# A change to a kernel

A Trainium2 kernel in raw Bass. Each change is traced through the code before it is run; then its result is given, and at the end why.

## The inputs

From the reference program:

~~~python
D_MODEL = 1024
BATCH = 1
SEQ = 256
DEPTH = 2
MEM_LEN = 256
EPS = 1e-6
SB_HEADS = 8
SB_HEAD_DIM = 64
SB_WIDTH = SB_HEADS * SB_HEAD_DIM
SB_BLOCK = 128
GLA_HEADS = 4
GLA_DK = 64
GLA_DV = 128
GLA_KW = GLA_HEADS * GLA_DK
GLA_VW = GLA_HEADS * GLA_DV
GLA_GATE_RANK = 16
GLA_GATE_TAU = 16.0
GLA_CHUNK = 64
CA_HEADS = 4
CA_HEAD_DIM = 128
CA_WIDTH = CA_HEADS * CA_HEAD_DIM
N_BRANCH = 3
IN_SPLITS = (SB_WIDTH, SB_WIDTH, SB_WIDTH, GLA_KW, GLA_KW, GLA_VW, GLA_GATE_RANK, GLA_VW, CA_WIDTH, N_BRANCH * D_MODEL)
IN_WIDTH = 3 * SB_WIDTH + 2 * GLA_KW + 2 * GLA_VW + GLA_GATE_RANK + CA_WIDTH + N_BRANCH * D_MODEL
D_FF = 2816
N_EXPERTS = 8
TOP_K = 2
D_FF_EXPERT = 3584
N_DENSE = (DEPTH + 1) // 2
N_MOE = DEPTH // 2
kernel_name = 'hybrid_sb_gla_memxattn_moe_trunk'
_drawn_inputs = setup_inputs
def setup_inputs(seed: int = 0) -> dict:
    key = jax.random.key(seed)
    ks = jax.random.split(key, 24)
    f32 = jnp.float32
    L = DEPTH
    def nrm(k, shape, fan_in):
        return jax.random.normal(k, shape, f32) * (fan_in ** -0.5)
    def gain(k, shape):
        return 1.0 + 0.1 * jax.random.normal(k, shape, f32)
    return {
        'x': jax.random.normal(ks[0], (BATCH, SEQ, D_MODEL), f32),
        'mem': jax.random.normal(ks[1], (BATCH, MEM_LEN, D_MODEL), f32),
        'mix_norm_g': gain(ks[2], (L, D_MODEL)),
        'w_in': nrm(ks[3], (L, D_MODEL, IN_WIDTH), D_MODEL),
        'sb_q_g': gain(ks[4], (L, SB_HEAD_DIM)),
        'sb_k_g': gain(ks[5], (L, SB_HEAD_DIM)),
        'gla_a_up': nrm(ks[6], (L, GLA_GATE_RANK, GLA_KW), GLA_GATE_RANK),
        'gla_a_b': 0.1 * jax.random.normal(ks[7], (L, GLA_KW), f32),
        'gla_o_g': gain(ks[8], (L, GLA_DV)),
        'ca_q_g': gain(ks[9], (L, CA_HEAD_DIM)),
        'ca_k_g': gain(ks[10], (L, CA_HEAD_DIM)),
        'mem_norm_g': gain(ks[11], (L, D_MODEL)),
        'w_mem_kv': nrm(ks[12], (L, D_MODEL, 2 * CA_WIDTH), D_MODEL),
        'w_br_sb': nrm(ks[13], (L, SB_WIDTH, D_MODEL), SB_WIDTH),
        'w_br_gla': nrm(ks[14], (L, GLA_VW, D_MODEL), GLA_VW),
        'w_br_ca': nrm(ks[15], (L, CA_WIDTH, D_MODEL), CA_WIDTH),
        'w_out': nrm(ks[16], (L, D_MODEL, D_MODEL), D_MODEL),
        'ffn_norm_g': gain(ks[17], (L, D_MODEL)),
        'ff_w_gate_up': nrm(ks[18], (N_DENSE, D_MODEL, 2 * D_FF), D_MODEL),
        'ff_w_down': nrm(ks[19], (N_DENSE, D_FF, D_MODEL), D_FF),
        'moe_w_router': nrm(ks[20], (N_MOE, D_MODEL, N_EXPERTS), D_MODEL),
        'moe_w_gate_up': nrm(ks[21], (N_MOE, N_EXPERTS, D_MODEL, 2 * D_FF_EXPERT), D_MODEL),
        'moe_w_down': nrm(ks[22], (N_MOE, N_EXPERTS, D_FF_EXPERT, D_MODEL), D_FF_EXPERT),
    }
def setup_inputs(seed=0):
    import zlib
    import numpy as np
    out = dict(_drawn_inputs(seed))
    spreads = {}
    factors = {'ca_q_g': 2.844}
    for name, (base, spread) in spreads.items():
        noise = np.random.default_rng([zlib.crc32(name.encode()), seed]).standard_normal(out[name].shape)
        drawn = base * np.exp(spread * noise) if base else spread * noise
        out[name] = __import__('jax').numpy.asarray(drawn.astype(out[name].dtype))
    for name, factor in factors.items():
        out[name] = (out[name] * factor).astype(out[name].dtype)
    return out
~~~

## The kernel

This version passes the check below. Parts that the changes do not touch are left out, as marked.

~~~python
from contextlib import ExitStack
import concourse.bass as bass
from concourse import mybir
F32 = mybir.dt.float32
F32R = mybir.dt.float32r
I32 = mybir.dt.int32
U32 = mybir.dt.uint32
ALU = mybir.AluOpType
ACT = mybir.ActivationFunctionType
AX = mybir.AxisListType
P = 128
SEQ, DM, MEM = 256, 1024, 256
NT = SEQ // P
KT = DM // P
LAYERS = 2
EPS = 1e-6
BW = 512
SB_HEADS, SB_DH = 8, 64
GLA_HEADS, GLA_DK, GLA_DV, GLA_CHUNK, GATE_RANK, GATE_TAU = 4, 64, 128, 64, 16, 16.0
CA_HEADS, CA_DH = 4, 128
BRANCHES = 3
D_FF, EXPERTS, D_EXP = 2816, 8, 3584
# ... lines 23 to 28 left out
RAW, SPLIT = 5, 5
AHEAD = SPLIT - 1
CA_DELAY = 6
# ... lines 32 to 38 stand in the diff
STEP = [(c, min(DM, D_EXP - c)) for c in range(0, D_EXP, DM)]
STEPS = len(STEP)
GU = [KT * w // EXP_SLAB for _, w in STEP]
DN = [w // P * DM // EXP_SLAB for _, w in STEP]
# ... lines 43 to 49 stand in the diff
SLOTS = EXPERTS + OVER
TURNS = 4
BIAS = 32
GAINS = 16 * LAYERS * 9
class Product:
    def __init__(self, name, layer, kind, lhs, slabs, width, banks, taker):
# ... lines 56 to 60 left out
        elif name == "ff_down":
# ... lines 62 to 68 left out
def product_table(w_in, w_mem_kv, w_br, w_out, ff_gu, ff_down, w_router):
# ... lines 70 to 72 left out
        p.first = sum(len(q.slabs) for q in table)
        p.end = p.first + len(slabs)
        p.before = [q for q in table if q.banks & banks][-3:]
# ... lines 76 to 80 left out
    def cols(name, layer, w, c, width, lhs, taker, pair=None):
# ... lines 82 to 116 left out
def trunk(nc, x_in, mem_in, mix_norm_g, w_in, sb_q_g, sb_k_g, gla_a_up, gla_a_b, gla_o_g, ca_q_g,
# ... lines 118 to 122 left out
    PRE = len(flat)
# ... lines 124 to 126 left out
    with ExitStack() as ctx:
        def sb(name, shape, dt=F32):
            return ctx.enter_context(nc.sbuf_tensor(name, shape, dt))
        def sem(name):
            return ctx.enter_context(nc.semaphore(name))
# ... lines 132 to 137 left out
        half = sb("half", [P, 16])
# ... lines 139 to 145 left out
        slot_i = sb("slot_i", [1, 1 + EXPERTS + OVER], I32)
        topu = sb("topu", [P, NT, EXPERTS], U32)
        token_of = sb("token_of", [P, 1], I32)
        with ExitStack() as trunk_only:
            def early(name, shape, dt=F32):
                return trunk_only.enter_context(nc.sbuf_tensor(name, shape, dt))
# ... lines 152 to 169 left out
            xt0 = early("xt0", [P, 2, KT, SEQ], F32R)
            r1 = early("r1", [P, 8192], F32R)
            a_up = early("a_up", [BIAS + 1, LAYERS, GLA_HEADS * GLA_DK])
        exp_raw_a = sb("exp_raw_a", [P, 10, EXP_SLAB])
        hs = sb("hs", [P, DM])
        exp_hi = sb("exp_hi", [P, EXP_RING, EXP_SLAB], F32R)
# ... lines 176 to 182 stand in the diff
        hts_end = sb("hts_end", [P, 2, HT_END, P], F32R)
        sel = sb("sel", [P, NT, P])
        selT = sb("selT", [P, SEQ], F32R)
        small = sb("small", [P, 1024])
        fold = sb("fold", [P, P], F32R)
        ysp = hts[:, :, :, :].rearrange("p s k c -> p s (k c)")
        xt1 = r1[:, 0:4096].rearrange("p (s k t) -> p s k t", s=2, k=KT)
# ... lines 190 to 220 left out
        E = EXPERTS
# ... lines 222 to 230 left out
        count, key, rank, cap, few = (sm(240 + 8 * i, E) for i in range(5))
# ... lines 232 to 235 left out
        pa = ctx.enter_context(nc.psum_tensor("pa", [P, 4 * BW], F32))
        ps = ctx.enter_context(nc.psum_tensor("ps", [P, 4 * BW], F32))
        raw_ready = [sem(f"raw_ready{i}") for i in range(RAW)]
        hi_ready, lo_ready, slab_used = sem("hi_ready"), sem("lo_ready"), sem("slab_used")
        taken = {"act": sem("act_took"), "dve": sem("dve_took"), "rows": sem("tile_took")}
        tile_done = sem("tile_done")
        side_ready, side_free = sem("side_ready"), sem("side_free")
        first_tile = [sem("mem_tile0_loaded"), sem("mem_tile1_loaded")]
        mem_reloaded = sem("mem_reloaded")
        x_loaded, gain_loaded, gains_loaded = (sem(n) for n in (
            "x_loaded", "gain_loaded", "gains_loaded"))
        consts = sem("consts")
        norm_sq, norm_ms, norm_rs, norm_done = (sem(f"norm_{n}") for n in ("sq", "ms", "rs", "done"))
        turn_ready, turn_hi, turn_lo = sem("turn_ready"), sem("turn_hi"), sem("turn_lo")
        head_ms, head_rs, head_scaled, head_done = (sem(f"head_{n}") for n in (
            "ms", "rs", "scaled", "done"))
        sb_sp, sb_uu, sb_um, sb_min, sb_exp, sb_wm, sb_hi = (sem(f"sb_{n}") for n in (
            "softplus", "u", "u_masked", "arg", "weight", "weight_masked", "hi"))
        gla_lg, gla_la, gla_exp, gla_dec, gla_sc, gla_zero, gla_mask, gla_state, \
            gla_o, gla_scaled, gla_hi = (sem(f"gla_{n}") for n in (
                "lg", "la", "exp", "dec", "scores", "zero", "masked", "states", "o",
                "scaled", "hi"))
        ca_max, ca_exp, ca_scaled, ca_pt, ca_ptv, ca_hi = (sem(f"ca_{n}") for n in (
            "max", "exp", "scaled", "pT_act", "pT_dve", "hi"))
        branch_lo = sem("branch_lo")
        merge_step = sem("merge_step")
        ff_h, ff_hi, ff_lo = (sem(f"ff_{n}") for n in ("h", "hi", "lo"))
        act_step, dve_step, pool_step = sem("act_step"), sem("dve_step"), sem("pool_step")
        r_const, r_assign, r_wd, r_table = (sem(f"route_{n}") for n in (
            "consts", "assigned", "weights", "table"))
        h_stored = sem("h_stored")
# ... lines 267 to 274 stand in the diff
        more_ready = [sem(f"more_ready{i}") for i in range(EXP_RAW)]
        def raw_slot(j):
            return w_raw[:, j % RAW, :]
        exp_slots = [exp_raw_a[:, n, :] for n in range(7)] + [exp_raw_b[:, 3, :]] \
            + [exp_raw_a[:, n, :] for n in (8, 9, 7)] + [exp_raw_b[:, n, :] for n in (1, 2, 0)]
        W_RAW_SLOT, GATES_SLOT, XT_SLOT, HN_SLOT = 8, 10, 11, 13
        assert len(exp_slots) == EXP_RAW
# ... lines 282 to 287 left out
        def in_order(side_work, product, alone):
            waiting = []
            def side():
                while waiting:
                    try:
                        next(waiting[0][1])
# ... lines 294 to 296 left out
            def finish(name=None):
                while waiting and (name is None or any(n == name for n, _ in waiting)):
                    side()
            alone["start"]()
            for p in table:
# ... lines 302 to 313 left out
                elif p is last_down:
                    waiting.append(("memory", alone["memory"](p.layer + 1)))
# ... lines 316 to 373 left out
        def _(sp):
            for t in range(NT):
                sp.dma_start(hn[:, t, :], memory_in[:, t, :]).then_inc(first_tile[t], 16)
            for s, src in enumerate(flat):
                if s == 2:
                    sp.dma_start(xs[:, :, :], tokens).then_inc(x_loaded, 16)
                if s >= RAW:
                    sp.wait_ge(lo_ready, s - RAW + 1)
                dst = raw_slot(s)[:, 0:sizes[s]]
# ... lines 383 to 395 stand in the diff
                        sp.wait_ge(norm_done, NT * (3 * LAYERS))
                    if j == XT_SLOT:
                        sp.wait_ge(slab_used, PRE)
                    if j == HN_SLOT:
                        sp.wait_ge(gathered, 1)
                        sp.wait_ge(h_stored, 16)
                    dst = exp_slots[j % EXP_RAW].rearrange("p (k n) -> p k n", k=n)
                    sp.dma_start(dst, src).then_inc(more_ready[j % EXP_RAW], 16)
                    j += 1
                def cols(c, w):
                    n = EXP_SLAB // w
                    for k in range(0, KT, n):
                        load(gate_up[bass.ds(e, 1), :, k:k + n, c:c + w]
                             .rearrange("e p k n -> p (e k) n"), n)
                def rows(s):
                    c, w = STEP[s]
                    n = EXP_SLAB // DM
                    for k in range(c // P, (c + w) // P, n):
                        load(down[bass.ds(e, 1), :, k:k + n, :].rearrange("e p k n -> p (e k) n"),
                             n)
                for s, (c, w) in enumerate(STEP):
                    cols(c, w)
                    cols(D_EXP + c, w)
                    if s > 0:
# ... lines 420 to 431 stand in the diff
            sp.wait_ge(stored, NT * 16)
        @block.gpsimd
        def _(pool):
# ... lines 435 to 623 left out
            slots = pool.value_load(slot_i[0:1, 0:1], min_val=EXPERTS, max_val=SLOTS)
# ... lines 625 to 627 left out
        def _(act):
# ... lines 629 to 634 left out
            def split(s):
                act.wait_ge(raw_ready[s % RAW], 16 * (s // RAW + 1))
                if s >= SPLIT:
                    act.wait_ge(slab_used, s - SPLIT + 1)
                n = sizes[s]
                act.activation(w_hi[:, s % SPLIT, 0:n], raw_slot(s)[:, 0:n], ACT.Copy)\
                    .then_inc(hi_ready, 1)
# ... lines 642 to 657 left out
            def turned(dst, banks, t):
# ... lines 659 to 661 left out
                act.activation(dst[:, 0, :, t * P:(t + 1) * P],
                               banks[:, t * DM:(t + 1) * DM].rearrange("p (k t) -> p k t", k=KT),
                               ACT.Copy).then_inc(turn_hi, 1)
# ... lines 665 to 691 left out
            def ffn_norm(l):
                last = l == LAYERS - 1
# ... lines 694 to 708 left out
            def bank(p, t):
# ... lines 710 to 713 left out
            def product(p, side, finish):
# ... lines 715 to 720 left out
                act.wait_ge(slab_used, p.end)
# ... lines 722 to 760 left out
            def sb_work(l):
                for c in range(SB_HEADS // 2):
# ... lines 763 to 778 left out
                    act.activation(ot[0][:, 0, c, :], ps[:, 0:SEQ], ACT.Copy).then_inc(sb_hi, 1)
                    yield
            def gla_work(l):
# ... lines 782 to 809 left out
                for par in range(2):
                    src = ps[:, par * BW:(par + 1) * BW].rearrange("p (b t d) -> p t b d", b=2, t=NT)
# ... lines 812 to 819 left out
                for t in range(NT):
                    act.activation(ot[1][:, 0, :, t * P:(t + 1) * P],
                                   ps[:, t * BW:(t + 1) * BW].rearrange("p (h t) -> p h t", h=4),
                                   ACT.Copy, scale=head_gains[:, l, 2:3]).then_inc(gla_hi, 1)
                yield
            def ca_work(l):
# ... lines 826 to 840 left out
                act.activation(pT[:, 0, :, :].rearrange("p h t -> p (h t)"), ps[:, 0:2 * BW],
                               ACT.Copy).then_inc(ca_pt, 1)
# ... lines 843 to 845 left out
                act.activation(ot[0][:, 0, :, :].rearrange("p h t -> p (h t)"), ps[:, 0:2 * BW],
                               ACT.Copy).then_inc(ca_hi, 1)
                yield
            blocks = 0
            def ff_work(width, k0):
# ... lines 851 to 854 left out
                for t in range(NT):
                    act.activation(ht[:, 0, k0:k0 + n, t * P:(t + 1) * P],
                                   ps[:, t * BW:t * BW + width].rearrange("p (k t) -> p k t", k=n),
                                   ACT.Copy).then_inc(ff_hi, 1)
                yield
            def side_work(p):
                l = p.layer
                for name in side_names(p):
                    yield name, (head_work() if name == "head" else sb_work(l) if name == "sb"
                                 else gla_work(l) if name == "gla" else ca_work(l) if name == "ca"
                                 else ff_work(p.width, hidden_tile(p)))
            in_order(side_work, product, {"start": start, "memory": memory, "x_norm": x_norm,
                                          "x_turn": x_turn, "ffn_tokens": ffn_norm})
# ... lines 868 to 892 stand in the diff
                at = i * EXP_SLABS
                used = 0
                def uses(n):
# ... lines 896 to 902 stand in the diff
                    act.wait_ge(low_folded, folds + (2 * s + up))
                    act.activation(low_part[:, 0:w], pa[:, up * DM:up * DM + w], ACT.Copy)\
                        .then_inc(low_ready, 1)
                def silu(s):
                    w = STEP[s][1]
                    if few:
                        act.wait_ge(low_folded, folds + (2 * s + 1))
                    else:
                        act.wait_ge(slab_used, at + (PRE + used))
                    act.activation(hs[:, 0:w], pa[:, 0:w], ACT.Silu).then_inc(e_silu, 1)
                def hidden_hi(s):
                    act.wait_ge(e_turned, i * STEPS + (s + 1))
                    dst, src = (hts, ps[:, DM:2 * DM]) if s < STEPS - 1 else \
                        (hts_end, pa[:, BW:2 * BW])
                    w = FEW if few else P
                    act.activation(dst[:, 0, :, 0:w],
                                   src.rearrange("p (k c) -> p k c", c=P)[:, :, 0:w], ACT.Copy)\
                        .then_inc(e_hi, 1)
                def choice_hi():
# ... lines 922 to 928 stand in the diff
                    half = GU[s] // 2
                    uses(GU[s])
                    if few:
                        low(s, 0)
                        if s > 1:
                            hidden_hi(s - 1)
                        uses(half)
                        if s == 1:
                            hidden_hi(s - 1)
                        silu(s)
                        uses(half)
                        low(s, 1)
                    else:
                        if s > 0:
                            hidden_hi(s - 1)
                        silu(s)
                        uses(GU[s])
                    if s == 0:
                        choice_hi()
                    elif s < STEPS - 1:
                        uses(DN[s - 1])
# ... lines 950 to 960 stand in the diff
            act.wait_ge(r_table, 1)
            slots = act.value_load(slot_i[0:1, 0:1], min_val=EXPERTS, max_val=SLOTS)
            with act.Fori(1, 7, 2) as i:
                expert(i, False, True)
                expert(i + 1, True, False, i * STEPS)
            with act.Fori(7, slots) as i:
                expert(i, False, False)
            act.wait_ge(slab_used, slots * EXP_SLABS + PRE)
            for c in range(0, DM, BW):
                act.activation(ysp[:, 0, c:c + BW], ps[:, c:c + BW], ACT.Copy).then_inc(y_hi, 1)
        @block.vector
        def _(dve):
# ... lines 973 to 979 left out
            def splits_until(n):
                nonlocal done
                while done < min(n, PRE):
                    s, w = done, sizes[done]
                    dve.wait_ge(hi_ready, s + 1)
                    dve.tensor_tensor(w_lo[:, s % SPLIT, 0:w], raw_slot(s)[:, 0:w],
                                      w_hi[:, s % SPLIT, 0:w].bitcast(F32), ALU.subtract)\
                        .then_inc(lo_ready, 1)
# ... lines 988 to 1051 left out
            def ffn_norm(l):
                last = l == LAYERS - 1
# ... lines 1054 to 1069 left out
            def take(p, t):
# ... lines 1071 to 1074 left out
                else:
                    dve.wait_ge(slab_used, p.end)
# ... lines 1077 to 1094 left out
            def product(p, side, finish):
# ... lines 1096 to 1102 left out
                dve.wait_ge(slab_used, p.end)
# ... lines 1104 to 1116 left out
                elif p.name == "router":
                    at = min(p.banks) * BW
                    dve.tensor_copy(logitT, pa[0:E, at:at + SEQ]).then_inc(taken["dve"], 1)
# ... lines 1120 to 1185 left out
            def gla_work(l):
                visit()
                dve.wait_ge(gla_lg, l + 1)
                dve.scalar_tensor_tensor(out=la.rearrange("p a b -> p (a b)"), in0=ps[:, 0:BW],
                                         scalar=0.0, in1=lg.rearrange("p a b -> p (a b)"),
                                         op0=ALU.min, op1=ALU.subtract).then_inc(gla_la, 1)
# ... lines 1192 to 1201 left out
                for t in range(NT):
                    v = ps[:, t * BW:(t + 1) * BW].rearrange("p (a b t) -> p a b t", a=2, b=2)
                    cols = slice(t * P, (t + 1) * P)
# ... lines 1205 to 1212 left out
                for c in range(3):
# ... lines 1214 to 1218 left out
                    last = (c + 1) * GLA_CHUNK - 1
# ... lines 1220 to 1244 left out
                for t in range(NT):
                    cols = slice(t * P, (t + 1) * P)
# ... lines 1247 to 1290 left out
            def ff_work(width, k0):
# ... lines 1292 to 1295 left out
                for t in range(NT):
                    cols = slice(t * P, (t + 1) * P)
# ... lines 1298 to 1322 left out
            link(dve.tensor_tensor(pick2, every, topi[:, :, 1:2].broadcast_to([P, NT, E]),
                                   ALU.is_equal))
# ... lines 1325 to 1339 stand in the diff
                                          .rearrange("p (t e) -> p t e", t=NT), scalar=1.0,
                                          in1=assign, op0=ALU.add, op1=ALU.mult))
            for t in range(NT):
# ... lines 1343 to 1356 stand in the diff
                dve.sem_inc(low_folded, STEPS)
                dve.sem_inc(low_ready, STEPS)
                link(dve.memset(ozero, 0.0))
# ... lines 1360 to 1365 stand in the diff
                pairs = [P, E, E]
# ... lines 1367 to 1372 stand in the diff
                link(dve.tensor_scalar(cap, few, float(FEW - CAP), float(CAP), ALU.mult, ALU.add))
                link(dve.tensor_tensor(over, count, cap, ALU.is_gt))
                link(dve.tensor_tensor_scan(oidx, over, ozero, 0.0, ALU.add, ALU.add))
# ... lines 1376 to 1381 stand in the diff
                                       order.unsqueeze(2).broadcast_to(three), ALU.is_equal))
                link(dve.tensor_tensor(spare, spare, over.unsqueeze(1).broadcast_to(three), ALU.mult))
                link(dve.tensor_tensor(mtmp, mk, iota_e.unsqueeze(1).broadcast_to(every_slot),
# ... lines 1385 to 1390 stand in the diff
                link(dve.tensor_tensor(w2, w1, wd, ALU.mult))
                link(dve.tensor_tensor(pick1, pick1, w1.unsqueeze(2).broadcast_to([P, NT, E]),
                                       ALU.mult))
# ... lines 1394 to 1399 stand in the diff
                for t in range(NT):
                    link(dve.tensor_tensor(mtmp, mk, pos[:, t:t + 1, :].broadcast_to(every_slot),
                                           ALU.mult))
                    link(dve.tensor_reduce(slot_pos[:, t, 0:SLOTS], mtmp, AX.X, ALU.add))
                    link(dve.tensor_tensor(slot_pos[:, t, E:SLOTS], slot_pos[:, t, E:SLOTS], base,
                                           ALU.subtract))
# ... lines 1406 to 1411 stand in the diff
                                  ALU.subtract).then_inc(y_lo, 1)
            def add_slot(i):
                for t in range(NT):
                    dve.wait_ge(scattered, i * NT + (t + 1))
                    q = (1 - t) * DM
                    dve.scalar_tensor_tensor(out=xs[:, t, :], in0=ps[:, q:q + DM],
                                             scalar=slot_comb[:, t, bass.ds(i, 1)],
                                             in1=xs[:, t, :], op0=ALU.mult, op1=ALU.add)\
                        .then_inc(added, 1)
            def expert(i, few, next_few, folds=0):
                nonlocal j
                at = i * EXP_SLABS
                used = 0
                def uses(n):
# ... lines 1426 to 1432 stand in the diff
                        dve.wait_ge(low_folded, folds + (2 * s + 2))
                    else:
                        dve.wait_ge(slab_used, at + (PRE + used))
                    dve.wait_ge(e_silu, i * STEPS + (s + 1))
                    dve.tensor_tensor(hs[:, 0:w], pa[:, DM:DM + w], hs[:, 0:w], ALU.mult)\
                        .then_inc(e_h, 1)
                def hidden_lo(s):
                    dve.wait_ge(e_hi, i * STEPS + (s + 1))
                    dst, src = (hts, ps[:, DM:2 * DM]) if s < STEPS - 1 else \
                        (hts_end, pa[:, BW:2 * BW])
                    w = FEW if few else P
                    lo = dst[:, 0, :, FEW:P] if few else dst[:, 1, :, :]
                    dve.tensor_tensor(lo, src.rearrange("p (k c) -> p k c", c=P)[:, :, 0:w],
                                      dst[:, 0, :, 0:w].bitcast(F32), ALU.subtract)\
                        .then_inc(e_lo, 1)
                def choose_next():
                    dve.wait_ge(selt_turned, i + 1)
                    for t in range(NT):
                        dve.tensor_scalar(sel[:, t, :], (iota_few if next_few else iota_c)[:, :],
                                          slot_pos[:, t, bass.ds(i + 1, 1)], None,
                                          ALU.is_equal).then_inc(sel_ready, 1)
                def name_tokens():
# ... lines 1455 to 1461 stand in the diff
                    if few and s == 1:
                        uses(half)
                        hidden(0)
                        choose_next()
                        uses(half)
                        uses(half)
                        hidden_lo(0)
                        uses(half)
                        uses(DN[0])
                        name_tokens()
                        hidden(1)
                        continue
# ... lines 1474 to 1487 stand in the diff
                    if 0 < s < STEPS - 1:
                        uses(DN[s - 1])
                        if few:
# ... lines 1491 to 1504 stand in the diff
            dve.wait_ge(r_table, 1)
            slots = dve.value_load(slot_i[0:1, 0:1], min_val=EXPERTS, max_val=SLOTS)
            with dve.Fori(1, 7, 2) as i:
                expert(i, False, True)
                expert(i + 1, True, False, i * STEPS)
            with dve.Fori(7, slots) as i:
                expert(i, False, False)
            for c in range(2):
                cols = slice(c * BW, (c + 1) * BW)
                dve.wait_ge(y_hi, slots + c)
                dve.tensor_tensor(ysp[:, 1, cols], ps[:, cols], ysp[:, 0, cols].bitcast(F32),
                                  ALU.subtract).then_inc(y_lo, 1)
            add_slot(slots)
        @block.tensor
        def _(pe):
# ... lines 1520 to 1562 left out
            def passes(dst, hi, lo, m_hi, m_lo, first, last):
                pe.matmul(dst, hi, m_hi, start=first, stop=False)
                pe.matmul(dst, hi, m_lo, start=False, stop=False)
                return pe.matmul(dst, lo, m_hi, start=False, stop=last)
            def product(p, side, finish):
# ... lines 1568 to 1587 left out
                def multiply(n, tiles):
                    s = p.first + n
                    pe.wait_ge(lo_ready, s + 1)
# ... lines 1591 to 1599 left out
                    for kk in range(per):
                        k = n * per + kk
                        for t in tiles:
                            hi, lo = (lhs[:, h, k, t * P:(t + 1) * P] for h in range(2))
# ... lines 1604 to 1613 left out
                for g, group in enumerate(p.groups):
                    if g not in p.by_tile:
                        if g == 0:
                            ready(range(NT))
                        multiply(group[0], range(NT)).then_inc(slab_used, 1)
                        side()
                        continue
                    for t in range(NT):
                        if g == 0:
                            ready([t])
                        for i, n in enumerate(group):
                            ins = multiply(n, [t])
                            last = n == group[-1]
                            if t == NT - 1:
                                ins.then_inc(slab_used, 1)
# ... lines 1629 to 1655 left out
            def mm(dst, a, b, start, stop):
                return pe.matmul(dst, a, b, start=start, stop=stop, skip_group_check=True)
# ... lines 1658 to 1692 left out
            def gla_work(l):
# ... lines 1694 to 1722 left out
                for b in range(2):
                    for t in range(NT):
                        for h in range(2):
                            r = slice(h * GLA_DK, (h + 1) * GLA_DK)
                            cols = slice(t * P, (t + 1) * P)
# ... lines 1728 to 1838 left out
            mm(ps[:, 2 * E:3 * E], ones[:, :], assign[:, 1, :], False, True).then_inc(side_ready, 1)
# ... lines 1840 to 1844 left out
            def scatter(n, halves=1):
                pe.wait_ge(selt_ready, n)
                pe.wait_ge(y_lo, n + (halves - 1))
                for t in range(NT):
                    for c in range(2):
                        for h in range(2):
                            dst = (1 - t) * DM + c * BW
                            ins = mm(ps[:, dst:dst + BW], selT[:, t * P:(t + 1) * P],
                                     ysp[:, h, c * BW:(c + 1) * BW], h == 0, h == 1)
                    ins.then_inc(scattered, 1)
            pe.wait_ge(sel_ready, NT)
            for k in range(KT):
                for t in range(NT):
# ... lines 1858 to 1883 stand in the diff
                    pe.wait_ge(low_ready, folds + (2 * s + up + 1))
                    for c in range(0, STEP[s][1], BW):
                        ins = mm(pa[:, up * DM + c:up * DM + c + BW], fold[:, :],
                                 low_part[:, c:c + BW], False, True)
                    ins.then_inc(low_folded, 1)
                def turn_hidden(s):
                    pe.wait_ge(e_h, i * STEPS + (s + 1))
                    dst = ps[:, DM:2 * DM] if s < STEPS - 1 else pa[:, BW:2 * BW]
# ... lines 1892 to 1895 left out
                def turn_choice():
# ... lines 1897 to 1901 left out
                    ins.then_inc(selt_turned, 1)
                def turn_tokens_of_next():
                    pe.wait_ge(token_loaded, i * 16 + 16)
                    for k in range(KT):
                        ins = pe.transpose(ps[:, DM + k * P:DM + (k + 1) * P],
                                           xg_tok[:, k * P:(k + 1) * P], ident[:, :])
                    ins.then_inc(gathered, 1)
                def down(s, part):
                    nonlocal j
                    src = hts if s < STEPS - 1 else hts_end
                    pe.wait_ge(e_lo, i * STEPS + (s + 1))
                    n = EXP_SLAB // DM
                    for q in part:
                        pe.wait_ge(lo_ready, at + (PRE + j + 1))
# ... lines 1916 to 1928 stand in the diff
                    if s > 0:
                        pe.wait_ge(e_silu, i * STEPS + s)
                    block(0, s, first)
                    if few and s == 1:
                        fold_low(0, 1)
                    block(0, s, second)
                    if s == 0 and type(i) is not int:
                        scatter(i)
                    if s == 1:
                        pe.wait_ge(selt_ready, i + 1)
                    elif s == 2:
# ... lines 1940 to 1961 left out
                half = DN[STEPS - 2] // 2
                if few:
# ... lines 1964 to 1967 left out
                    down(STEPS - 2, range(half - 1, half))
                else:
                    down(STEPS - 2, range(half))
                    turn_tokens_of_next()
                turn_hidden(STEPS - 1)
                down(STEPS - 2, range(half, 2 * half))
                down(STEPS - 1, range(DN[STEPS - 1]))
            pe.sem_inc(scattered, NT)
            expert(0, False)
            pe.wait_ge(r_table, 1)
# ... lines 1978 to 1984 stand in the diff
_INS = ["x", "mem", "mix_norm_g", "w_in", "sb_q_g", "sb_k_g", "gla_a_up", "gla_a_b", "gla_o_g",
        "ca_q_g", "ca_k_g", "mem_norm_g", "w_mem_kv", "w_br_sb", "w_br_gla", "w_br_ca", "w_out",
        "ffn_norm_g", "ff_w_gate_up", "ff_w_down", "moe_w_router", "moe_w_gate_up", "moe_w_down"]
def kernel(**inputs):
# ... lines 1989 to 1993 left out
    for name in _INS:
        a = np.ascontiguousarray(inputs[name])
        arrays[f"in_{name}"] = a
        args.append(nc.dram_tensor(f"in_{name}", a.shape, mybir.dt.from_np(a.dtype),
# ... lines 1998 to 2001 left out
~~~

## The check

Each version is built for the chip and then run in the instruction-level simulator with its race detector on. The run must end, and the outputs must be finite and agree with the reference within bounds. A version can fail by a data race, a semaphore race, a deadlock, NaN or inf, wrong values, a read of memory that it has not written, or a refusal by the build. The simulator fills memory that was never written with NaN and refuses most reads of bytes that still belong to an earlier tile.

## Change 1, to the kernel above

~~~diff
--- before.py
+++ after.py
@@ -32,7 +32,6 @@
 GROUP = 4
 EXP_SLAB = 2048
 EXP_RAW, EXP_RING = 14, 3
-EXP_AHEAD = EXP_RING
 FF_BLOCKS = [(c, min(BW, D_FF - c)) for c in range(0, D_FF, BW)]
 FF_PARTS = [FF_BLOCKS[:3], FF_BLOCKS[3:]]
 FF_KT = 3 * BW // P
@@ -43,7 +42,23 @@
 EXP_SLABS = sum(2 * a + b for a, b in zip(GU, DN))
 HT = DM // P
 HT_END = STEP[-1][1] // P
-assert EXP_SLABS % EXP_RAW == 0 and EXP_SLABS % EXP_RING == 0
+assert EXP_SLABS % EXP_RAW == 0
+UNSPLIT = (1, 5, 9, 13, 21, 25)
+assert max(UNSPLIT) < EXP_SLABS - EXP_RAW
+def ring_plan(few):
+    plan, holders = [], [n - EXP_RING for n in range(EXP_RING)]
+    for j in range(EXP_SLABS):
+        if few and j in UNSPLIT:
+            plan.append(None)
+            continue
+        place = sum(x is not None for x in plan) % EXP_RING
+        plan.append((place, holders[place]))
+        holders[place] = j
+    assert holders == [EXP_SLABS - EXP_RING + n for n in range(EXP_RING)]
+    return plan
+RINGS = {few: ring_plan(few) for few in (False, True)}
+def counted(few, j):
+    return 2 if j + 1 < EXP_SLABS and RINGS[few][j + 1] is None else 1
 CAP, FEW = P, P // 2
 FEW_SLOTS = 3
 OVER = 3
@@ -176,7 +191,11 @@
         exp_lo = sb("exp_lo", [P, EXP_RING, EXP_SLAB], F32R)
         low_part = sb("low_part", [P, DM], F32R)
         exp_raw_b = sb("exp_raw_b", [P, 4, EXP_SLAB])
-        xg = sb("xg", [P, 2, KT, P], F32R)
+        xg_a = sb("xg_a", [P, KT, P], F32R)
+        with nc.sbuf_tensor("xg_full", [P, KT, P], F32) as xg_full:
+            pass
+        xg_b = sb("xg_b", [P, KT, P], F32R)
+        xg = (xg_a, xg_b)
         hts = sb("hts", [P, 2, HT, P], F32R)
         with nc.sbuf_tensor("xg_tok", [P, DM], F32) as xg_tok:
             pass
@@ -267,8 +286,8 @@
         low_ready, low_folded = sem("low_ready"), sem("low_folded")
         sel_ready, token_found, token_ready, token_seen, token_loaded = (sem(n) for n in (
             "sel_ready", "token_found", "token_ready", "token_seen", "token_loaded"))
-        gathered, xg_hi, xg_lo, selt_turned, selt_ready = (sem(n) for n in (
-            "gathered", "xg_hi", "xg_lo", "selt_turned", "selt_ready"))
+        gathered, xg_hi, xg_lo, xg_whole, selt_turned, selt_ready = (sem(n) for n in (
+            "gathered", "xg_hi", "xg_lo", "xg_whole", "selt_turned", "selt_ready"))
         e_silu, e_h, e_turned, e_hi, e_lo, y_hi, y_lo, scattered, added = (sem(n) for n in (
             "e_silu", "e_h", "e_turned", "e_hi", "e_lo", "y_hi", "y_lo", "scattered", "added"))
         stored = sem("stored")
@@ -383,13 +402,14 @@
                 if len(src.shape) == 3:
                     dst = dst.rearrange("p (k n) -> p k n", k=src.shape[1])
                 sp.dma_start(dst, src).then_inc(raw_ready[s % RAW], 16)
-            def expert_slabs(e, i):
+            def expert_slabs(e, i, few):
                 gate_up = moe_gate_up[0].rearrange("e (k p) n -> e p k n", p=P)
                 down = moe_down[0].rearrange("e (k p) n -> e p k n", p=P)
                 j = 0
                 def load(src, n):
                     nonlocal j
-                    sp.wait_ge(lo_ready, i * EXP_SLABS + (PRE + j - EXP_RAW + 1))
+                    free = slab_used if few and j - EXP_RAW in UNSPLIT else lo_ready
+                    sp.wait_ge(free, i * EXP_SLABS + (PRE + j - EXP_RAW + 1))
                     if j == W_RAW_SLOT:
                         sp.wait_ge(lo_ready, PRE)
                     if j == GATES_SLOT:
@@ -420,12 +440,16 @@
                         rows(s - 1)
                 rows(STEPS - 1)
             sp.wait_ge(merge_step, NT * BRANCHES * LAYERS)
-            expert_slabs(0, 0)
+            expert_slabs(0, 0, False)
             sp.wait_ge(r_table, 1)
             slots = sp.value_load(slot_i[0:1, 0:1], min_val=EXPERTS, max_val=SLOTS)
-            with sp.Fori(1, slots) as i:
-                e = sp.value_load(slot_i[0:1, bass.ds(i + 1, 1)], min_val=0, max_val=EXPERTS - 1)
-                expert_slabs(e, i)
+            def expert_of(i):
+                return sp.value_load(slot_i[0:1, bass.ds(i + 1, 1)], min_val=0, max_val=EXPERTS - 1)
+            with sp.Fori(1, 7, 2) as i:
+                expert_slabs(expert_of(i), i, False)
+                expert_slabs(expert_of(i + 1), i + 1, True)
+            with sp.Fori(7, slots) as i:
+                expert_slabs(expert_of(i), i, False)
             for t in range(NT):
                 sp.wait_ge(added, slots * NT + (t + 1))
                 sp.dma_start(result[:, t, :], xs[:, t, :]).then_inc(stored, 16)
@@ -868,25 +892,30 @@
             act.preload_act_table_set("exp_and_others")
             act.wait_ge(slab_used, PRE)
             j = 0
-            def expert_split(i, n):
+            def expert_split(i, few, used):
                 nonlocal j
-                while j < min(n, EXP_SLABS):
-                    act.wait_ge(more_ready[j % EXP_RAW], i * (16 * EXP_SLABS // EXP_RAW)
-                                + 16 * (j // EXP_RAW + 1))
-                    act.wait_ge(slab_used, i * EXP_SLABS + (PRE + j - EXP_RING + 1))
-                    act.activation(exp_hi[:, j % EXP_RING, :], exp_slots[j % EXP_RAW], ACT.Copy)\
-                        .then_inc(hi_ready, 1)
+                while j < EXP_SLABS:
+                    if RINGS[few][j] is not None:
+                        place, holder = RINGS[few][j]
+                        if holder >= used:
+                            return
+                        act.wait_ge(more_ready[j % EXP_RAW], i * (16 * EXP_SLABS // EXP_RAW)
+                                    + 16 * (j // EXP_RAW + 1))
+                        act.wait_ge(slab_used, i * EXP_SLABS + (PRE + holder + 1))
+                        act.activation(exp_hi[:, place, :], exp_slots[j % EXP_RAW], ACT.Copy)\
+                            .then_inc(hi_ready, counted(few, j))
                     j += 1
-            expert_split(0, EXP_AHEAD)
+            expert_split(0, False, 0)
             act.wait_ge(r_assign, 1)
             act.activation(wd, wd, ACT.Exp).then_inc(r_wd, 1)
             act.preload_act_table_set("silu_and_others")
             def tokens_hi(n, few):
                 act.wait_ge(gathered, n)
                 w = FEW if few else P
-                act.activation(xg[:, 0, :, 0:w],
-                               ps[:, DM:2 * DM].rearrange("p (k c) -> p k c", k=KT)[:, :, 0:w],
-                               ACT.Copy).then_inc(xg_hi, 1)
+                src = ps[:, DM:2 * DM].rearrange("p (k c) -> p k c", k=KT)[:, :, 0:w]
+                if few:
+                    act.activation(xg_full[:, :, 0:w], src, ACT.Copy).then_inc(xg_whole, 2)
+                act.activation(xg_a[:, :, 0:w], src, ACT.Copy).then_inc(xg_hi, 1)
             tokens_hi(1, False)
             def expert(i, few, next_few, folds=0):
                 nonlocal j
@@ -896,7 +925,7 @@
                     nonlocal used
                     for _ in range(n):
                         used += 1
-                        expert_split(i, used + EXP_AHEAD)
+                        expert_split(i, few, used)
                 def low(s, up):
                     w = STEP[s][1]
                     act.wait_ge(slab_used, at + (PRE + used))
@@ -922,7 +951,7 @@
                     act.wait_ge(selt_turned, i + 1)
                     act.activation(selT[:, :], ps[:, DM:DM + SEQ], ACT.Copy).then_inc(selt_ready, 1)
                 if type(i) is not int:
-                    expert_split(i, EXP_AHEAD)
+                    expert_split(i, few, 0)
                     act.wait_ge(slab_used, at + PRE)
                     act.activation(ysp[:, 0, :], ps[:, 0:DM], ACT.Copy).then_inc(y_hi, 1)
                 for s in range(STEPS):
@@ -950,11 +979,14 @@
                 half = DN[STEPS - 2] // 2
                 if few:
                     tokens_hi(i + 2, next_few)
-                uses(half)
-                if not few:
+                    uses(half - 1)
+                    hidden_hi(STEPS - 1)
+                    uses(half + 1)
+                else:
+                    uses(half)
                     tokens_hi(i + 2, next_few)
-                hidden_hi(STEPS - 1)
-                uses(half)
+                    hidden_hi(STEPS - 1)
+                    uses(half)
                 uses(DN[STEPS - 1])
                 j = 0
             expert(0, False, False)
@@ -1325,15 +1357,19 @@
             link(dve.tensor_tensor(wd.unsqueeze(2), top[:, :, 1:2], top[:, :, 0:1], ALU.subtract))
             dve.tensor_tensor(assign, pick1, pick2, ALU.add).then_inc(r_assign, 1)
             j = 0
-            def expert_split(i, n):
+            def expert_split(i, few, used, at_most=EXP_SLABS):
                 nonlocal j
-                while j < min(n, EXP_SLABS):
-                    dve.wait_ge(hi_ready, i * EXP_SLABS + (PRE + j + 1))
-                    dve.tensor_tensor(exp_lo[:, j % EXP_RING, :], exp_slots[j % EXP_RAW],
-                                      exp_hi[:, j % EXP_RING, :].bitcast(F32), ALU.subtract)\
-                        .then_inc(lo_ready, 1)
+                while j < at_most:
+                    if RINGS[few][j] is not None:
+                        place, holder = RINGS[few][j]
+                        if holder >= used:
+                            return
+                        dve.wait_ge(hi_ready, i * EXP_SLABS + (PRE + j + 1))
+                        dve.tensor_tensor(exp_lo[:, place, :], exp_slots[j % EXP_RAW],
+                                          exp_hi[:, place, :].bitcast(F32), ALU.subtract)\
+                            .then_inc(lo_ready, counted(few, j))
                     j += 1
-            expert_split(0, 1)
+            expert_split(0, False, 0, 1)
             link(dve.memset(slot_pos, 0.0))
             visit()
             link(dve.scalar_tensor_tensor(out=pos, in0=ps[:, 0:NT * E]
@@ -1343,14 +1379,14 @@
                 dve.tensor_scalar(sel[:, t, :], iota_c[:, :], pos[:, t, 0:1], None,
                                   ALU.is_equal).then_inc(sel_ready, 1)
             link(dve.tensor_copy(count, ps[:, NT * E:(NT + 1) * E]))
-            expert_split(0, EXP_AHEAD)
+            expert_split(0, False, 0)
             def tokens_lo(n, few):
                 dve.wait_ge(xg_hi, n)
                 w = FEW if few else P
-                dst = xg[:, 0, :, FEW:P] if few else xg[:, 1, :, :]
+                dst = xg_a[:, :, FEW:P] if few else xg_b[:, :, :]
                 dve.tensor_tensor(dst,
                                   ps[:, DM:2 * DM].rearrange("p (k c) -> p k c", k=KT)[:, :, 0:w],
-                                  xg[:, 0, :, 0:w].bitcast(F32), ALU.subtract).then_inc(xg_lo, 1)
+                                  xg_a[:, :, 0:w].bitcast(F32), ALU.subtract).then_inc(xg_lo, 1)
             tokens_lo(1, False)
             def slot_tables():
                 dve.sem_inc(added, NT)
@@ -1360,6 +1396,7 @@
                 link(dve.memset(slot_comb, 0.0))
                 link(dve.memset(fold[:, :].bitcast(F32), 0.0))
                 link(dve.tensor_copy(fold[:, 0:FEW], ident[:, FEW:P]))
+                yield
                 link(dve.scalar_tensor_tensor(out=key, in0=count, scalar=float(E), in1=iota_e,
                                               op0=ALU.mult, op1=ALU.add))
                 link(dve.memset(key[:, 0:1], -1.0))
@@ -1367,6 +1404,7 @@
                 link(dve.tensor_tensor(ahead_of, key.unsqueeze(2).broadcast_to(pairs),
                                        key.unsqueeze(1).broadcast_to(pairs), ALU.is_gt))
                 link(dve.tensor_reduce(rank, ahead_of, AX.X, ALU.add))
+                yield
                 link(dve.tensor_scalar(few, rank, 1.0, None, ALU.is_ge))
                 link(dve.scalar_tensor_tensor(out=few, in0=rank, scalar=float(FEW_SLOTS), in1=few,
                                               op0=ALU.is_le, op1=ALU.mult))
@@ -1376,6 +1414,7 @@
                 link(dve.tensor_scalar(slotf[:, 0:1], oidx[:, E - 1:E], float(E), None, ALU.add))
                 link(dve.tensor_tensor(mk[:, 0:E, :], rank.unsqueeze(1).broadcast_to(pairs),
                                        rank_of_slot.unsqueeze(2).broadcast_to(pairs), ALU.is_equal))
+                yield
                 three, every_slot = [P, OVER, E], [P, SLOTS, E]
                 spare = mk[:, E:SLOTS, :]
                 link(dve.tensor_tensor(spare, oidx.unsqueeze(1).broadcast_to(three),
@@ -1385,6 +1424,7 @@
                                        ALU.mult))
                 link(dve.tensor_reduce(slotf[:, 1:1 + SLOTS], mtmp, AX.X, ALU.add))
                 dve.tensor_copy(slot_i[0:1, :], slotf[0:1, :]).then_inc(r_table, 1)
+                yield
                 dve.wait_ge(r_wd, 1)
                 link(dve.tensor_scalar(w1, wd, 1.0, None, ALU.add))
                 link(dve.reciprocal(w1, w1))
@@ -1394,6 +1434,7 @@
                 link(dve.tensor_tensor(pick2, pick2, w2.unsqueeze(2).broadcast_to([P, NT, E]),
                                        ALU.mult))
                 link(dve.tensor_tensor(comb, pick1, pick2, ALU.add))
+                yield
                 link(dve.tensor_tensor(mtmp[:, 0:OVER, :], spare,
                                        cap.unsqueeze(1).broadcast_to(three), ALU.mult))
                 link(dve.tensor_reduce(base, mtmp[:, 0:OVER, :], AX.X, ALU.add))
@@ -1406,6 +1447,8 @@
                     link(dve.tensor_tensor(mtmp, mk, comb[:, t:t + 1, :].broadcast_to(every_slot),
                                            ALU.mult))
                     link(dve.tensor_reduce(slot_comb[:, t, 1:1 + SLOTS], mtmp, AX.X, ALU.add))
+                    yield
+            tables = slot_tables()
             def output_lo(n):
                 dve.wait_ge(y_hi, n)
                 dve.tensor_tensor(ysp[:, 1, :], ps[:, 0:DM], ysp[:, 0, :].bitcast(F32),
@@ -1426,7 +1469,9 @@
                     nonlocal used
                     for _ in range(n):
                         used += 1
-                        expert_split(i, used + EXP_AHEAD)
+                        expert_split(i, few, used)
+                        if type(i) is int:
+                            next(tables, None)
                 def hidden(s):
                     w = STEP[s][1]
                     if few:
@@ -1455,7 +1500,7 @@
                     dve.wait_ge(token_found, i + 1)
                     dve.tensor_copy(token_of[:, :], ps[:, DM:DM + 1]).then_inc(token_ready, 1)
                 if type(i) is not int:
-                    expert_split(i, EXP_AHEAD)
+                    expert_split(i, few, 0)
                     output_lo(i)
                 for s in range(STEPS):
                     half = GU[s] // 2
@@ -1474,14 +1519,15 @@
                     uses(GU[s])
                     if s > 0:
                         hidden_lo(s - 1)
-                    elif type(i) is int:
-                        slot_tables()
-                    else:
+                    elif type(i) is not int:
                         add_slot(i)
                     uses(GU[s])
                     if not few:
                         hidden(s)
                         if s == 0:
+                            if type(i) is int:
+                                for _ in tables:
+                                    pass
                             choose_next()
                         elif s == 1:
                             name_tokens()
@@ -1491,14 +1537,16 @@
                             hidden(s)
                 half = DN[STEPS - 2] // 2
                 if few:
+                    hidden(STEPS - 1)
+                    uses(half - 1)
+                    hidden_lo(STEPS - 1)
                     tokens_lo(i + 2, next_few)
-                uses(half)
-                if few:
-                    hidden(STEPS - 1)
+                    uses(half + 1)
                 else:
+                    uses(half)
                     tokens_lo(i + 2, next_few)
-                hidden_lo(STEPS - 1)
-                uses(half)
+                    hidden_lo(STEPS - 1)
+                    uses(half)
                 uses(DN[STEPS - 1])
                 j = 0
             expert(0, False, False)
@@ -1858,26 +1906,38 @@
                     ins = mm(ps[:, DM + k * P:DM + (k + 1) * P], hn[:, t, k * P:(k + 1) * P],
                              sel[:, t, :], k % 4 == 0 and t == 0, t == NT - 1)
             ins.then_inc(gathered, 1)
-            def expert(i, few, folds=0):
+            def expert(i, few, folds=0, wholes=0):
                 at = i * EXP_SLABS
                 j = 0
-                def terms(dst, src, k, cols, first, last):
-                    m_hi, m_lo = exp_hi[:, j % EXP_RING, cols], exp_lo[:, j % EXP_RING, cols]
+                def terms(dst, hi, lo, cols, first, last):
+                    place = RINGS[few][j][0]
+                    m_hi, m_lo = exp_hi[:, place, cols], exp_lo[:, place, cols]
                     if not few:
-                        return passes(dst, src[:, 0, k, :], src[:, 1, k, :], m_hi, m_lo, first, last)
-                    pe.matmul(dst, src[:, 0, k, :], m_hi, start=first, stop=False)
-                    return pe.matmul(dst, src[:, 0, k, :], m_lo, start=False, stop=last)
+                        return passes(dst, hi, lo, m_hi, m_lo, first, last)
+                    pe.matmul(dst, hi, m_hi, start=first, stop=False)
+                    return pe.matmul(dst, hi, m_lo, start=False, stop=last)
                 def block(bank, s, part):
                     nonlocal j
                     w = STEP[s][1]
                     n = EXP_SLAB // w
                     for q in part:
-                        pe.wait_ge(lo_ready, at + (PRE + j + 1))
+                        split = RINGS[few][j] is not None
+                        if split:
+                            pe.wait_ge(lo_ready, at + (PRE + j + 1))
+                        else:
+                            pe.wait_ge(more_ready[j % EXP_RAW], i * (16 * EXP_SLABS // EXP_RAW)
+                                       + 16 * (j // EXP_RAW + 1))
                         for kk in range(n):
                             k = q * n + kk
                             for c in range(0, w, BW):
-                                ins = terms(pa[:, bank * DM + c:bank * DM + c + BW], xg, k,
-                                            slice(kk * w + c, kk * w + c + BW), k == 0, k == KT - 1)
+                                cols = slice(kk * w + c, kk * w + c + BW)
+                                dst = slice(bank * DM + c, bank * DM + c + BW)
+                                if split:
+                                    ins = terms(pa[:, dst], xg_a[:, k, :], xg_b[:, k, :], cols,
+                                                k == 0, k == KT - 1)
+                                else:
+                                    ins = mm(pa[0:FEW, dst], xg_full[:, k, 0:FEW],
+                                             exp_slots[j % EXP_RAW][:, cols], False, False)
                         ins.then_inc(slab_used, 1)
                         j += 1
                 def fold_low(s, up):
@@ -1916,13 +1976,15 @@
                         for kk in range(n):
                             k = q * n + kk
                             for c in range(0, DM, BW):
-                                ins = terms(ps[:, c:c + BW], src, k,
+                                ins = terms(ps[:, c:c + BW], src[:, 0, k, :], src[:, 1, k, :],
                                             slice(kk * DM + c, kk * DM + c + BW),
                                             s == 0 and k == 0, s == STEPS - 1 and k == HT_END - 1)
                         ins.then_inc(slab_used, 1)
                         j += 1
                 pe.wait_ge(xg_hi, i + 1)
                 pe.wait_ge(xg_lo, i + 1)
+                if few:
+                    pe.wait_ge(xg_whole, wholes)
                 for s in range(STEPS):
                     n = GU[s]
                     first, second = range(n // 2), range(n // 2, n)
@@ -1978,7 +2040,7 @@
             slots = pe.value_load(slot_i[0:1, 0:1], min_val=EXPERTS, max_val=SLOTS)
             with pe.Fori(1, 7, 2) as i:
                 expert(i, False)
-                expert(i + 1, True, i * STEPS)
+                expert(i + 1, True, i * STEPS, i + 1)
             with pe.Fori(7, slots) as i:
                 expert(i, False)
             scatter(slots, 2)
~~~

### Trace

1. Hunks in order.
- Constants: `EXP_AHEAD` goes; `UNSPLIT`, `ring_plan`, `RINGS`, `counted` come.
- SBUF: `xg` becomes `xg_a` and `xg_b`; `xg_full` (F32) is freed just before `xg_b`. New semaphore `xg_whole`.
- SP: slot wait on `slab_used` or `lo_ready`; loop split into `Fori(1, 7, 2)` and `Fori(7, slots)`.
- ACT: `expert_split` follows `RINGS` (`exp_hi`, `hi_ready`); `tokens_hi` also writes `xg_full`; few tail reordered.
- DVE: same for `exp_lo`, `lo_ready`; `slot_tables` becomes a generator stepped in `uses`; few tail reordered.
- PE: unsplit slabs wait on `more_ready` and multiply raw slots into `pa[0:64]`; wait on `xg_whole`.

2. Slab numbers. Widths are 1024, 1024, 1024, 512, so GU = DN = [4, 4, 4, 2] and `EXP_SLABS` = 42. Load order: gate 0-3, up 4-7; gate 8-11, up 12-15, down 16-19; gate 20-23, up 24-27, down 28-31; gate 32-33, up 34-35, down 36-41. Each unsplit slab is the second of a gate or up block, k = 2, 3. None is a down slab, so `RINGS[few][j][0]` in `down` always exists. The asserts hold: 25 < 28; 36 split slabs, and slab 39 is the 34th, place 33 % 3 = 0, giving holders [39, 40, 41].

3. Do the counts stay at slab number plus one? Slab 0 adds 2, reaching `at+PRE+2`; slab 2 adds 1, reaching +3, which DVE and PE wait for at j = 2. Slab 24 adds 2, reaching +26; slab 41 ends at +42. Each semaphore has one producer, so a wait for +1 is met only by slab 0's increment.

4. Ring reuse in a few slot. Slabs are split at `used` = holder + 1: 0, 2, 3 at 0; 4 at 1; 6 at 3; 7 at 4; 8 at 5; 14 at 11; 17 at 15; 24 at 21; 28 at 25; from 29 on at j − 2. ACT waits `slab_used >= PRE + holder + 1` before writing `exp_hi[:, place]`, and DVE writes `exp_lo` after `hi_ready`. Outside the few tail, every split is emitted at or before the old point, on both engines alike, so no cycle is added here.

5. Raw slots. For j = 15 of a few slot SP waits `slab_used >= at+PRE+2`, the increment on slab 1's last matmul; j = 39 waits +26 for slab 25. For j < 14 the previous slot's slabs 28-41 are meant, all split, so `lo_ready` is right. PE waits `more_ready[j % 14]` at `i*48 + 16*(j//14+1)`: slab 13 needs i·48+16, slab 21 on slot 7 needs i·48+32. One DMA per semaphore is in flight. SP's few slots are 2, 4, 6, matching the other engines.

6. `xg_whole`. `tokens_hi(i+2, True)` runs in slots 1, 3, 5 and brings it to 2, 4, 6; PE passes `wholes = i + 1` = 2, 4, 6. These match.

7. Can `xg_full` and `xg_b` collide, taking them to share 4096 bytes? ACT writes `xg_full[:, :, 0:64]` after `gathered`, which in the full-slot branch is raised by transposes issued after all gate and up matmuls. The Trainium skill, "PSUM — Partial Sum Buffer", states that matmuls complete in program order, so the reads of `xg_b` are done. PE reads only columns 0:64, under the written name. In the few slot `terms` never issues `lo`. DVE rewrites all of `xg_b` after `xg_hi`, behind `gathered`, which comes after the step loop and so after slab 25; slot 3 reads it after `xg_lo`.

8. The new matmul. Both operands are F32 in SBUF, K = 128, M = 64, 512 columns, one bank. At k = 0 `start=True` came from a 128-row matmul on slab 0, which set the written bits, so rows 0-63 accumulate. Those rows receive hi·W for split slabs and the whole product for k = 2, 3; rows 64-127 hold lo·W for split slabs only and `fold` adds them down. The sum is complete and nothing is counted twice.

9. Neighbours of the added ACT copy. It reads `ps` banks 2-3, as does the `xg_a` copy behind it. DVE reads those banks after `xg_hi`, raised by the second copy. The same skill page calls the ScalarE queue strict FIFO, but the Trainium skill does not say outright that completion follows that order; the first copy's PSUM reads precede the second's in a FIFO, which leaves a small risk. PE overwrites those banks only past `xg_hi`, `xg_lo` and `xg_whole`.

10. Orderings that rode on `lo_ready`. `output_lo` is covered by the `y_lo` wait in `scatter`. `hidden(0)` sits after `used` = 10, and the old split of slab 12 at 10 never implied it. `name_tokens` precedes `hidden(1)`, and `turn_hidden(1)` waits on `e_h`. `hidden_lo(1)` is covered by `e_lo` in `down`. `add_slot` sits after `used` = 4: slab 7 used to imply it, now slab 8 does. That matters only if `turn_choice` writes `ps[:, DM:]` between those slabs with no wait of its own; its body and call site are left out.

11. Few tail. DVE has split through slab 38 at `used` = 36. `hidden(3)` needs `low_folded` at folds + 8, which needs ACT's `low(3, 1)`, emitted before the tail. PE's slabs 36 and 37 are ready, so whatever the order of the four left-out PE lines, it reaches the fold. ACT passes `gathered`, splits 39 after `slab_used` +37, then waits `e_turned`; PE turns after `e_h`. DVE splits 39, runs `hidden_lo(3)`, then `tokens_lo`, whose `xg_lo` the printed PE lines need only at the next slot. `uses(1) + uses(3) + uses(2)` still ends at 42. `hts_end` lies over `xg_tok`; ACT writes it after `gathered` and `e_turned`, DVE after `e_hi`.

12. The generator. It has 5 + 2 yields; the eight `uses` steps of slot 0 exhaust it, and the drain precedes `choose_next`, which reads `slot_pos`. The first piece follows `hi_ready` for slab 3, behind `slab_used >= PRE+1`, so trunk matmuls are finished when `fold` is written. `r_wd` is raised before ACT enters slot 0. The `sem_inc` lines still precede `r_table`. `few` inside `slot_tables` remains the outer slice of `small`. The body of `link` is left out; the interleaved splits touch none of the table buffers.

13. Space. `xg_a` plus `xg_b` is 8192 bytes, as `xg` was; one semaphore brings the total to about 106 of the 256 on the core, of which some are reserved.

14. Weighing. No printed line yields a fault. The riskiest new accesses are PE's reads of raw slots, closed by `free = slab_used if few and j - EXP_RAW in UNSPLIT`, and the `xg_full` overlay, closed by `act.wait_ge(gathered, n)` and `pe.wait_ge(xg_whole, wholes)`. What remains is a possible race around `add_slot` or the doubled PSUM read. The version is expected to pass.

Verdict before the run: it passes the check (chance of passing: 73 in 100).

### Result

The version passed the check. It also gave the right result on a Trainium2 chip.

## Why change 1 passed

A near version failed with a data race:

~~~text
PsumBankConflict: PSUM bank conflict (core 0): DVE READ(ps) and the earlier Activation READ(ps) both use PSUM bank 6, partitions 0-31, and nothing orders them: the earlier instruction is Activation instruction #553 and engine DVE is only synchronized with Activation instructions through #552.
Prior Instruction I-3474 : ACT Activation out=[dt.float32@xg_full_set:[[1024, 128], [128, 8], [1, 64]]] in=[dt.float32@ps_set+1024:[[2048, 128], [128, 8], [1, 64]], 0, 1, 0] func=ActivationFunctionType.Copy  update:S[xg_whole]+=2
[cut]
~~~

From that version to this one:

~~~diff
--- before.py
+++ after.py
@@ -914,7 +914,7 @@
                 w = FEW if few else P
                 src = ps[:, DM:2 * DM].rearrange("p (k c) -> p k c", k=KT)[:, :, 0:w]
-                act.activation(xg_a[:, :, 0:w], src, ACT.Copy).then_inc(xg_hi, 1)
                 if few:
                     act.activation(xg_full[:, :, 0:w], src, ACT.Copy).then_inc(xg_whole, 2)
+                act.activation(xg_a[:, :, 0:w], src, ACT.Copy).then_inc(xg_hi, 1)
             tokens_hi(1, False)
             def expert(i, few, next_few, folds=0):
~~~

The tightest place is `tokens_hi` ahead of a few slot. The change gives ACT a second read of `ps[:, DM:2 * DM]`, and DVE reads the same range in `tokens_lo` after only `dve.wait_ge(xg_hi, n)`; it never waits on `xg_whole`. The deciding rule is from the Trainium skill, "PSUM — Partial Sum Buffer": two engines on one bank and quadrant at once collide, read against read included.

The order of the two copies keeps it right. The copy into `xg_full` is issued first and `.then_inc(xg_hi, 1)` sits on the later copy into `xg_a`, so DVE's wait lies behind both reads on ACT's in-order queue. Before the change the copy into `xg[:, 0]` was ACT's only read in `tokens_hi`.

The near version swaps them. Its message names the `xg_full` copy, I-3474, `update:S[xg_whole]+=2`, as Activation instruction #553, with DVE synchronized only through #552, likely the `xg_a` copy. The message reports a DVE read of `ps`, but that instruction's line is cut; it is likely the one in `tokens_lo`. Bank 6 fits `ps_set+1024`: the third bank of `ps`, likely placed after the four of `pa`. By the message's wording the checker counts a wait on an ACT instruction as covering earlier ones; the skill calls that queue strict FIFO without stating completion order. The near version on a chip: not run.

The trace in hindsight. Step 9 decided it: DVE reads "after `xg_hi`, raised by the second copy". It treated the order as a small risk and did not test the swap, which is the near version's fault; its banks 2-3 of `ps` start at the message's bank 6. Step 7 assumed the `xg_full`/`xg_b` overlay; steps 10, 11 and 12 rested on left-out lines (`turn_choice`, the few tail on PE, `link`). The pass settles both doubts of step 14 for the checker: no race around `add_slot` or the doubled PSUM read. The chip result shows right values, not a rule for ACT completion order.

To carry over. When a change adds a second read of a PSUM range on one engine, check that what another engine waits on before touching that bank covers all of those reads, for instance because the semaphore is raised by the last of them or by a later compute instruction of that engine; read against read counts as a conflict.
